# A change to a kernel

A Trainium2 kernel in raw Bass. Each change is traced through the code before it is run; then its result is given, and at the end why.

## The inputs

From the reference program:

~~~python
D_MODEL = 1024
BATCH = 1
SEQ = 512
DEPTH = 1
DEC_BATCH = 8
DEC_SEQ = 1
PAST_LEN = 4096
PAGE_SIZE = 128
D_MIX = D_MODEL
D_SSM = D_MIX // 2
D_GMLP = D_MIX - D_SSM
SSM_GROUP = 16
N_SSM_GROUPS = D_SSM // SSM_GROUP
SSM_STATE = 64
CHUNK = 128
N_GMLP_HEADS = 4
GMLP_HEAD = D_GMLP // N_GMLP_HEADS
N_EXPERT_GROUPS = 4
EXPERTS_PER_GROUP = 8
N_EXPERTS = N_EXPERT_GROUPS * EXPERTS_PER_GROUP
TOP_K_INNER = 2
D_EXPERT = D_MODEL // 2
D_IN = 2 * D_SSM + 2 * D_GMLP
EPS = 1e-6
DT_MIN = 1e-3
DT_MAX = 1e-1
kernel_name = 'hymba_s5_gmlp_hmoe_step'
~~~

The reference program's inputs, by name, type and shape:

~~~text
x_prompt: float32 [1, 512, 1024]
x_sample: float32 [8, 1, 1024]
state_ssm_re: float32 [1, 8, 32, 64]
state_ssm_im: float32 [1, 8, 32, 64]
norm1_g: float32 [1, 1024]
w_in: float32 [1, 1024, 2048]
lam_re: float32 [1, 32, 64]
lam_im: float32 [1, 32, 64]
log_dt: float32 [1, 32]
ssm_b_re: float32 [1, 32, 64, 16]
ssm_b_im: float32 [1, 32, 64, 16]
ssm_c_re: float32 [1, 32, 16, 64]
ssm_c_im: float32 [1, 32, 16, 64]
ssm_d: float32 [1, 32, 16]
gmlp_norm_g: float32 [1, 4, 128]
gmlp_w_s: float32 [1, 4, 128, 128]
gmlp_b_s: float32 [1, 4, 128]
out_norm_ssm_g: float32 [1, 512]
out_norm_gmlp_g: float32 [1, 512]
w_out: float32 [1, 1024, 1024]
norm2_g: float32 [1, 1024]
w_router_group: float32 [1, 1024, 4]
b_router_group: float32 [1, 4]
w_router_expert: float32 [1, 1024, 32]
b_router_expert: float32 [1, 32]
w_gate: float32 [1, 32, 1024, 512]
w_up: float32 [1, 32, 1024, 512]
w_down: float32 [1, 32, 512, 1024]
final_norm_g: float32 [1024]
~~~

## The kernel

This version passes the check below. Parts that the changes do not touch are left out, as marked.

~~~python
import math
from contextlib import ExitStack
import concourse.bass as bass
from concourse import mybir
D = 1024
DS = 512
NP_, NS = 512, 8
NTOK = NP_ + NS
NT = 5
ROWS = [128, 128, 128, 128, NS]
KD = D // 128
NQ, NST = 16, 128
T = 4
NB = NP_ // T
UC = NB + 2 * NS
YC = NB + NS
NH, CH = 4, 128
NG, EPG, NE = 4, 8, 32
DE = 512
C = 64
MAXT = -(-NTOK // C)
NX = 2 * NTOK // (C + 1)
NTL = NE + NX + 1
NSLOT, UNIT = 6, 4096
EPS = 1e-6
INVALID = 4000
TWO_PI = 2.0 * math.pi
MAGIC = 12582912.0
# ... lines 29 to 32 left out
def build(nc, a, o):
    f32, i32, bf16 = mybir.dt.float32, mybir.dt.int32, mybir.dt.bfloat16
    ALU, ACT, AX = mybir.AluOpType, mybir.ActivationFunctionType, mybir.AxisListType
    ctx = ExitStack()
    with ctx:
        def sb(name, shape, dt=f32):
            return ctx.enter_context(nc.sbuf_tensor(name, shape, dt))
# ... lines 40 to 46 stand in the diff
        def view(at, *shape):
            n = math.prod(shape)
            v = arena[:, at:at + n]
            names = "abcde"[:len(shape)]
            if len(shape) == 1:
                return v
            return v.rearrange(f"p ({' '.join(names)}) -> p {' '.join(names)}",
                               **dict(zip(names, shape)))
# ... lines 55 to 62 left out
        U = view(9280, NQ, UC)
        VH = view(11584, 2, NQ, UC)
        PTst = view(11584, NQ, 2, T, 32)
        T4 = view(16192, 4, 1024)
        uT = slot(3, 4, NTOK)
        sigT = view(20288, 4, NTOK)
        prod1 = view(20288, NQ, T, 16)
        prod2 = view(10560, NQ, T, 16)
        prodq1 = view(9280, NQ, 5, 16)
        sq = view(20288, 4, NTOK)
        vb = view(22368, 4, DS)
        vbs = view(24416, DS)
        PT = slot(3, NQ, 2, NST)
        rot = slot(4, 2, NQ, NB)
# ... lines 77 to 88 left out
        x2 = view(4160, NT, D)
        hn2 = view(9280, 2, D)
        hn2T = view(11328, KD, 128)
        g2b = view(12352, D)
        gfb = view(13376, D)
        xg = view(14400, 2, D)
        xgT = view(16448, 2, KD, C)
        hT = view(17472, 2, 4, C)
# ... lines 97 to 103 stand in the diff
        lT = sb("lT", [128, 3, NQ])
        sc = sb("sc", [128, 16, NQ])
        Lp = sb("Lp", [128, 2, NQ, 5])
# ... lines 107 to 120 left out
        ss = sb("ss", [128, 4, 8])
        def small(at, *shape):
            return view(22368 + at, *shape)
        LG = small(0, NT, 36)
        eqb = small(180, NT, 32)
        cand = small(340, NT, 32)
        oh1 = small(500, NT, 32)
        oh2 = small(660, NT, 32)
        el2 = small(820, NT, 32)
# ... lines 130 to 136 stand in the diff
        xhh = view(11840, DE)
# ... lines 138 to 143 stand in the diff
        trib = sb("trib", [128, 128], bf16)
        oneb = sb("oneb", [128, 128], bf16)
# ... lines 146 to 153 stand in the diff
        igx = small(1684, 2)[0:C].bitcast(i32)
        ones = sb("ones", [128, 2])
        sqb = view(11584, 4, NTOK)
        srow = view(13700, NTOK)[0:64]
        rab = sb("rab", [128, 5, 2])
        tsm = view(16192, 4, 512)[0:NS]
        psA = ctx.enter_context(nc.psum_tensor("psA", [128, 4, 512], f32))
        psB = ctx.enter_context(nc.psum_tensor("psB", [128, 4, 512], f32))
        x_in = [sem(f"x_in{t}") for t in range(NT)]
        w_full = [sem(f"w_full{s}") for s in range(NSLOT)]
        lam_in, bc_in, c_in, h0_in, ws_in, misc_in, g1_in, gf_in = map(
            sem, "lam_in bc_in c_in h0_in ws_in misc_in g1_in gf_in".split())
        st_out = sem("st_out")
        consts, zs_zero, u_zero, ws_masked, pool_step = map(
            sem, "consts zs_zero u_zero ws_masked pool_step".split())
        dve_step, act_step = sem("dve_step"), sem("act_step")
        lraw_rdy, lam_ps, small_ps, small_ev = map(
            sem, "lraw_rdy lam_ps small_ps small_ev".split())
        xsq, ms_rdy, rms_rdy, rstd_rdy, x_scaled, xT_ps, hn_copied = map(
            sem, "xsq ms_rdy rms_rdy rstd_rdy x_scaled xT_ps hn_copied".split())
        pre_v, pre_a = sem("pre_v"), sem("pre_a")
        lp_rdy, qt_rdy, rot_rdy, ptst_rdy = map(sem, "lp_rdy qt_rdy rot_rdy ptst_rdy".split())
        xa_ps, u_copied, zp_ps, zs_copied, zT_ps, zT_used = map(
            sem, "xa_ps u_copied zp_ps zs_copied zT_ps zT_used".split())
        in_ps, in_ev = sem("in_ps"), sem("in_ev")
        pt_ps, pt_copied, m_ps, m_copied, v_ps, v_copied = map(
            sem, "pt_ps pt_copied m_ps m_copied v_ps v_copied".split())
        turned_im, scanned, h_rdy, hout_ps, hout_copied = map(
            sem, "turned_im scanned h_rdy hout_ps hout_copied".split())
# ... lines 183 to 205 stand in the diff
        w_gate_v = a["w_gate"][0].rearrange("e (p k) n -> e p (k n)", p=128)
        w_up_v = a["w_up"][0].rearrange("e (p k) n -> e p (k n)", p=128)
# ... lines 208 to 227 left out
        def _(sp):
# ... lines 229 to 238 left out
            sp.dma_start(g1[:, :], a["norm1_g"][0].rearrange("(p k) -> p k", k=KD)).then_inc(g1_in, 16)
# ... lines 240 to 254 left out
            sp.dma_start(gmg[:, :], a["gmlp_norm_g"].rearrange("o h d -> o (h d)").to_broadcast([128, DS])).then_inc(misc_in, 16)
            sp.dma_start(bsb[:, :, :].rearrange("p h i -> p (h i)"), a["gmlp_b_s"].rearrange("o h i -> o (h i)").to_broadcast([128, DS])).then_inc(misc_in, 16)
            sp.dma_start(w00[:, :, 0:1], a["gmlp_w_s"][:, :, 0, 0:1].to_broadcast([128, NH, 1]), allow_slow_non_contiguous=True).then_inc(misc_in, 16)
            sp.dma_start(w00[:, :, 1:2], a["gmlp_b_s"][:, :, 0:1].to_broadcast([128, NH, 1]), allow_slow_non_contiguous=True).then_inc(misc_in, 16)
# ... lines 259 to 267 left out
            for j, src in enumerate((hout[0:NQ, 0, :], hout[NQ:2 * NQ, 0, :], hout[:, 1, :], hout[:, 2, :])):
                sp.dma_start(o[2 + j][0].rearrange("b (q g) s -> (b q) (g s)", g=2), src).then_inc(st_out, 16)
            sp.wait_ge(y_ps, 4)
            for t in range(NT):
                sp.dma_start(x2[0:ROWS[t], t, :], xsrc(t)).then_inc(x_in[t], 16)
            sp.wait_ge(zT_ps, 4)
            unit(0, (ring[:, 0, :], w_gate_v[1]))
            sp.wait_ge(st_out, 16 * 5)
            sp.wait_ge(yb_rdy, 5)
            sp.wait_ge(sq_rdy, 9)
            for s, w in zip(EXP_SLOTS[0], (w_gate_v, w_up_v, w_down_v)):
                unit(s, (ring[:, s, :], w[0]))
            for n, t in enumerate(ORDER):
                sp.wait_ge(hn2_rdy, n + 1)
                sp.dma_start(hn2_d[t * 128:t * 128 + ROWS[t], :], hn2[0:ROWS[t], n % 2, :]).then_inc(hn2_out[n % 2], 16)
# ... lines 283 to 286 left out
            with sp.Fori(0, (NE - 2) // 2) as i:
                for u in range(2):
                    e = i * 2 + 2 + u
                    g, up, dn = EXP_SLOTS[u]
                    sp.wait_ge(gu_used, i * 2 + u + 1)
                    sp.dma_start(ring[:, g, :], w_gate_v[bass.ds(e, 1)].rearrange("e p n -> p (e n)")).then_inc(w_full[g], 16)
                    sp.dma_start(ring[:, up, :], w_up_v[bass.ds(e, 1)].rearrange("e p n -> p (e n)")).then_inc(w_full[up], 16)
                    sp.wait_ge(dn_ps, i * 2 + u + 1)
                    sp.dma_start(ring[:, dn, :], w_down_v[bass.ds(e, 1)].rearrange("e p n -> p (e n)")).then_inc(w_full[dn], 16)
# ... lines 296 to 306 stand in the diff
                sp.dma_start(dst, x2[0:ROWS[t], t, :]).then_inc(f_out, 16)
            sp.wait_ge(f_out, 16 * NT)
        @block.scalar
        def _(act):
            A = nc.scalar.activation
            steps = [0]
            def link(ins):
                steps[0] += 1
                ins.then_inc(act_step, 1)
                act.wait_ge(act_step, steps[0])
            act.wait_ge(ms_rdy, 1)
            junk = [view(D * t, D) if t < 4 else view(20288, D) for t in range(NT)]
            for t in range(NT):
                act.wait_ge(x_in[t], 16)
                A(junk[t][0:ROWS[t]], xrow(t), ACT.Square, accum_out=st[0:ROWS[t], t:t + 1]).then_inc(xsq, 1)
            act.wait_ge(ms_rdy, 2)
            A(st[:, 8:13], st[:, 8:13], ACT.Sqrt).then_inc(rms_rdy, 1)
            act.wait_ge(rstd_rdy, 1)
            for t in range(NT):
                A(xrow(t), xrow(t), ACT.Copy, scale=st[0:ROWS[t], 16 + t:17 + t]).then_inc(x_scaled, 1)
# ... lines 327 to 330 left out
            A(sc[:, 3, :], sc[:, 0, :], ACT.Exp, scale=4.0).then_inc(pre_a, 1)
            A(sc[:, 4, :], sc[:, 2, :], ACT.Sin).then_inc(pre_a, 1)
            A(sc[:, 5, :], sc[:, 2, :], ACT.Sin, scale=0.5).then_inc(pre_a, 1)
# ... lines 334 to 338 left out
            def u_copy(ql, e):
                src = psB[32 * ql:32 * ql + 32, :, :].rearrange("p m (b j) -> p j m b", j=T)[:, 3 - e]
                dst = U[32 * e:32 * e + 32, :, 0:NB].rearrange("p (m l) b -> p l m b", l=4)[:, ql]
                return dst, src
            act.wait_ge(zs_zero, 1)
            sample_copy(0)
            act.wait_ge(xa_ps, 4)
            act.wait_ge(qt_rdy, 1)
            act.wait_ge(ptst_rdy, 1)
            for e in range(T):
                for ql in range(2):
                    ins = A(*u_copy(ql, e), ACT.Copy)
            ins.then_inc(u_copied, 1)
            sample_copy(1)
            for m in range(4):
                act.wait_ge(in_ps, m + 1)
                if m == 0:
                    act.wait_ge(ptst_rdy, 1)
                A(sigT[:, m, 0:NP_], psA[:, 2 + m % 2, :], ACT.Sigmoid).then_inc(in_ev, 1)
            act.wait_ge(zT_ps, 2)
            A(sigT[:, :, NP_:NTOK], psA[:, 1, 0:32].rearrange("p (m n) -> p m n", m=4), ACT.Sigmoid).then_inc(zT_used, 1)
            for g in range(8):
                act.wait_ge(pt_ps, g + 1)
                A(PT[:, 2 * g:2 * g + 2, :, :].rearrange("p q r s -> p (q r s)"), psB[:, g % 4, :], ACT.Copy).then_inc(pt_copied, 1)
            def v_gelu(c):
                act.wait_ge(in_ps, 5 + c)
                A(vb[:, c, :], psA[:, 2 + c % 2, :], ACT.Gelu).then_inc(in_ev, 1)
            sample_copy(2)
            act.wait_ge(qt_rdy, 1)
            v_gelu(0)
            for w in range(4):
                for r in range(2):
                    act.wait_ge(v_ps, 2 * w + r + 1)
                    A(VH[:, r, 4 * w:4 * w + 4, :], by_pair(psB)[:, 4 * r:4 * r + 4, 0:UC], ACT.Copy).then_inc(v_copied, 1)
# ... lines 373 to 379 stand in the diff
                if m == 3:
                    act.wait_ge(gq, 1)
                    A(st[:, 24:44], st[:, 24:44], ACT.Sqrt).then_inc(gr, 1)
# ... lines 383 to 385 left out
            A(uT[:, :, NP_:NTOK], psA[:, 1, 0:32].rearrange("p (m n) -> p m n", m=4), ACT.Gelu).then_inc(zT_used, 1)
            for ql in range(4):
# ... lines 388 to 394 left out
                A(mixT[32 * ql:32 * ql + 32, 0:4, NP_:NTOK], src, ACT.Gelu).then_inc(y_ev, 1)
            for m in range(4):
                act.wait_ge(ya_rdy, m + 1)
                A(sq[:, m, :], sigT[:, m, :], ACT.Square).then_inc(sq_rdy, 1)
            for h in range(NH):
                act.wait_ge(yb_rdy, h + 1)
                A(sqb[:, h, 0:NP_], uT[:, h, 0:NP_], ACT.Square).then_inc(sq_rdy, 1)
            act.wait_ge(yb_rdy, 5)
            A(sqb[:, :, NP_:NTOK], uT[:, :, NP_:NTOK], ACT.Square).then_inc(sq_rdy, 1)
            act.wait_ge(sum_ps, 1)
            A(srow[0:1, 0:NP_], psA[0:1, 2, :], ACT.Copy)
            A(srow[32:33, 0:NP_], psA[32:33, 2, :], ACT.Copy)
            A(srow[0:1, NP_:NTOK], psA[0:1, 3, 0:NS], ACT.Copy)
            A(srow[32:33, NP_:NTOK], psA[32:33, 3, 0:NS], ACT.Copy).then_inc(srow_rdy, 1)
            act.wait_ge(rab_ps, 1)
            act.dma_start(g2b, a["norm2_g"].to_broadcast([128, D])).then_inc(rest_in, 16)
            act.dma_start(gfb, a["final_norm_g"].unsqueeze(0).to_broadcast([128, D])).then_inc(rest_in, 16)
            act.dma_start(wr[:, :, 0:NG], a["w_router_group"][0].rearrange("(p k) n -> p k n", k=KD)).then_inc(rest_in, 16)
            act.dma_start(wr[:, :, NG:], a["w_router_expert"][0].rearrange("(p k) n -> p k n", k=KD)).then_inc(rest_in, 16)
            act.dma_start(brb[:, 0:NG], a["b_router_group"].to_broadcast([128, NG])).then_inc(rest_in, 16)
            act.dma_start(brb[:, NG:], a["b_router_expert"].to_broadcast([128, NE])).then_inc(rest_in, 16)
            act.wait_ge(rab_ms, 1)
            A(rab[:, :, :], rab[:, :, :], ACT.Sqrt).then_inc(rab_rt, 1)
            def norm2(n, t):
                r = ROWS[t]
                if n >= 2:
# ... lines 421 to 428 stand in the diff
                ps = (psB, psA)[t % 2]
                A(hn2T[:, :, 0:r], ps[:, 0:2, :].rearrange("p a (b n) -> p (a b) n", n=128)[:, :, 0:r], ACT.Copy).then_inc(hn2T_ev, 1)
            for n in range(3):
                norm2(n, n)
                if n:
                    hn2T_copy(n - 1, n - 1)
            act.wait_ge(o_ps, 4)
            for g in range(4):
                ins = A(tsm[:, g, :], psA[32 * g:32 * g + NS, 3, :], ACT.Copy, scale=rab[32 * g:32 * g + NS, 4, 0:1])
            ins.then_inc(o_sc, 1)
            norm2(3, 4)
            hn2T_copy(2, 2)
            hn2T_copy(3, 4)
            norm2(4, 3)
            hn2T_copy(4, 3)
            act.wait_ge(ex_in, 1)
# ... lines 445 to 451 stand in the diff
                A(sg[64:128, u, :], ps[0:64, 1, :], ACT.Silu).then_inc(sg_rdy, 1)
                if not first:
# ... lines 454 to 456 left out
                with act.If(x0 < x1), act.Fori(x0, x1) as x:
# ... lines 458 to 460 left out
                    A(xhT, other[:, 2, 0:256].rearrange("p (k c) -> p k c", k=4), ACT.Copy).then_inc(xx_hTev, 1)
                    act.wait_ge(xx_dn, x + 1)
                    A(xyst[0:C, 0:512], other[0:64, 0, :], ACT.Copy).then_inc(xx_y0, 1)
            def tail(s, n_stored, u):
                ps = (psA, psB)[u]
                act.wait_ge(hT_ps, s + 1)
                A(hT[:, u, :, :], ps[:, 2, 0:256].rearrange("p (k c) -> p k c", k=4), ACT.Copy).then_inc(hT_ev, 1)
                act.wait_ge(dn_ps, s + 1)
                stored(act, n_stored, u)
                A(yst[0:C, u, 0:512], ps[0:64, 3, :], ACT.Copy).then_inc(y0_ev, 1)
# ... lines 471 to 473 left out
            with act.Fori(1, NE // 2 - 1) as i:
                tile_step(i * 2 + 1, i, 1)
                tile_step(i * 2 + 2, i, 0)
            tile_step(NE - 1, NE // 2 - 1, 1)
            tail(NE - 1, NE // 2 - 1, 1)
# ... lines 479 to 487 stand in the diff
            steps = [0]
            def link(ins):
                steps[0] += 1
                ins.then_inc(dve_step, 1)
                dve.wait_ge(dve_step, steps[0])
            def tt(out, x, y, op):
# ... lines 494 to 499 stand in the diff
                               ldt[32:48, :].unsqueeze(2).to_broadcast([NQ, 2, 64])))
# ... lines 501 to 503 left out
            V.tensor_scalar(st[:, 8:13], st[:, 0:5], 1.0 / D, EPS, ALU.mult, ALU.add).then_inc(ms_rdy, 1)
# ... lines 505 to 509 left out
            for t in range(NT):
                dve.wait_ge(xT_ps, t + 1)
# ... lines 512 to 572 left out
                    V.tensor_copy(CT[64 * par:64 * par + 64, r], src)
            V.tensor_copy(WT[:, :, :].rearrange("p h i -> p (h i)"), psA[:, 1, :])
            V.tensor_copy(h0T[:, :, :, :].rearrange("p r n q -> p (r n q)"), psA[:, 0, 0:256]).then_inc(small_ev, 1)
            dve.wait_ge(consts, 2)
            Lb = lambda r: Lp[:, r, :, 0:T].unsqueeze(3).to_broadcast([128, NQ, T, 16])
            Bx = lambda r: Bc[:, r].unsqueeze(2).to_broadcast([128, NQ, T, 16])
            for r in range(2):
                link(tt(prod1, Lb(0), Bx(r), ALU.mult))
                link(tt(prod2, Lb(1), Bx(1 - r), ALU.mult))
# ... lines 582 to 586 left out
            V.memset(c[8], 0.0).then_inc(ptst_rdy, 1)
            def u_copy(ql, e):
                src = psB[32 * ql:32 * ql + 32, :, :].rearrange("p m (b j) -> p j m b", j=T)[:, 3 - e]
                dst = U[32 * e:32 * e + 32, :, 0:NB].rearrange("p (m l) b -> p l m b", l=4)[:, ql]
                return dst, src
            dve.wait_ge(xa_ps, 4)
            dve.wait_ge(qt_rdy, 1)
            for e in range(T):
                for ql in range(2, 4):
                    ins = V.tensor_copy(*u_copy(ql, e))
            ins.then_inc(u_copied, 1)
            dve.wait_ge(u_zero, 1)
# ... lines 599 to 661 left out
            V.tensor_scalar(st[:, 24:44], st[:, 24:44], 1.0 / 128, EPS, ALU.mult, ALU.add).then_inc(gq, 1)
# ... lines 663 to 672 left out
            tt(vsT, vsT, w00[:, :, 1:2].to_broadcast([128, NH, NS]), ALU.add).then_inc(hout_copied, 1)
# ... lines 674 to 678 left out
            for h in range(NH):
                yb, ub = mixT[:, 4 + h, 0:NP_], uT[:, h, 0:NP_]
                dve.wait_ge(s_ps, h + 1)
# ... lines 682 to 687 left out
            tt(mixT[:, 4:8, NP_:NTOK], ubs, gab[:, 4:8].unsqueeze(2).to_broadcast([128, NH, NS]), ALU.mult).then_inc(yb_rdy, 1)
            dve.wait_ge(rab_ps, 1)
# ... lines 690 to 693 left out
            link(ins)
# ... lines 695 to 707 stand in the diff
                                       ALU.mult, ALU.mult).then_inc(hn2_rdy, 1)
            def logits(n, t):
                r = ROWS[t]
                dve.wait_ge(lg_ps, n + 1)
                tt(LG[0:r, t, :], (psB, psA)[t % 2][0:r, 2, 0:36], brb[0:r], ALU.add).then_inc(lg_ev, 1)
# ... lines 713 to 734 left out
            R = lambda j: rs[:, j, :]
            def b(ap, n):
                return ap.unsqueeze(2).to_broadcast([128, NT, n])
            iota = iof[:, :].unsqueeze(1)
            def first_max(x, m, oh, n, scr):
                link(V.tensor_reduce(m, x, AX.X, ALU.max))
                link(tt(scr, x, b(m, n), ALU.is_ge))
                link(V.scalar_tensor_tensor(scr, scr, -1000.0, iota[:, :, 0:n].to_broadcast([128, NT, n]), ALU.mult, ALU.add))
                link(V.tensor_reduce(R(15), scr, AX.X, ALU.min))
# ... lines 744 to 751 stand in the diff
            link(V.tensor_reduce(R(1), cand[:, :, 0:NG], AX.X, ALU.add))
            link(V.reciprocal(R(2), R(1)))
            link(V.tensor_scalar(eqb[:, :, 0:NG], ohg, -1.0, BIG, ALU.add, ALU.mult))
# ... lines 755 to 759 left out
            tt(R(9), R(4), R(3), ALU.subtract).then_inc(ex_in, 1)
            link(tt(eqb, oh1, oh2, ALU.add))
            V.tensor_copy(ohb[:, :, :], eqb).then_inc(oh_rdy, 1)
            dve.wait_ge(ex_out, 2)
            link(V.tensor_scalar(R(10), R(9), 1.0, None, ALU.add))
# ... lines 765 to 805 stand in the diff
            def tail(s, n_stored, u):
                dve.wait_ge(dn_ps, s + 1)
                stored(dve, n_stored, u)
                V.tensor_copy(yst[0:C, u, 512:1024], (psA, psB)[u][64:128, 3, :]).then_inc(y1_ev, 1)
            def tile_step(s, i, u, first=False, last=False):
# ... lines 811 to 819 left out
                with dve.If(x0 < x1), dve.Fori(x0, x1) as x:
# ... lines 821 to 825 left out
                    V.tensor_copy(xyst[0:C, 512:1024], other[64:128, 0, :]).then_inc(xx_y1, 1)
# ... lines 827 to 830 left out
            with dve.Fori(1, NE // 2 - 1) as i:
                tile_step(i * 2 + 1, i, 1)
# ... lines 833 to 847 stand in the diff
                                       ALU.mult, ALU.mult).then_inc(f_done, 1)
        @block.gpsimd
        def _(pool):
            G = nc.gpsimd
            steps = [0]
            def link(ins):
                steps[0] += 1
                ins.then_inc(pool_step, 1)
                pool.wait_ge(pool_step, steps[0])
            def tt(out, x, y, op):
                return G.tensor_tensor(out, x, y, op)
# ... lines 859 to 863 left out
            for j in range(4):
                ins = G.tensor_copy(sel[32 * j:32 * j + NS, :], ident[32 * j:32 * j + NS, 32 * j:32 * j + NS])
            link(ins)
            G.memset(trib[:, :], 1.0).then_inc(consts, 1)
            link(G.memset(PTst, 0.0))
            link(G.memset(QT, 0.0))
            G.memset(MT, 0.0).then_inc(consts, 1)
# ... lines 871 to 884 stand in the diff
            pool.wait_ge(small_ev, 2)
            Lb = lambda r: Lp[:, r].unsqueeze(3).to_broadcast([128, NQ, 5, 16])
            Cx = lambda r: CT[:, r].unsqueeze(2).to_broadcast([128, NQ, 5, 16])
            QTe = QT.rearrange("p q r (e n) -> p q r e n", e=5)
            for r in range(2):
# ... lines 890 to 893 left out
                for g in range(2):
                    h = slice(64 * g, 64 * g + 64)
                    ins = tt(QTe[h, :, r, :, 16 * g:16 * g + 16], prodq1[h], prodq2[h], ALU.subtract)
                link(ins)
            G.memset(fx[:, :], 1.0).then_inc(qt_rdy, 1)
            pool.wait_ge(ptst_rdy, 1)
            G.memset(U[:, :, NB:UC], 0.0).then_inc(u_zero, 1)
            m_r, m_i = T4[:, 2, 0:NQ], T4[:, 2, NQ:2 * NQ]
            s1, s2 = T4[:, 2, 2 * NQ:3 * NQ], T4[:, 2, 3 * NQ:4 * NQ]
            def cmul(o_r, o_i, a_r, a_i, b_r, b_i, t1, t2):
                link(tt(t1, a_i, b_i, ALU.mult))
                link(tt(t2, a_r, b_r, ALU.mult))
                link(tt(o_r, t2, t1, ALU.subtract))
# ... lines 907 to 917 left out
            G.memset(fx[:, :], 1.0).then_inc(rot_rdy, 1)
            for h in range(2):
# ... lines 920 to 922 left out
                if h:
                    pool.wait_ge(h_rdy, 1)
# ... lines 925 to 941 stand in the diff
                return G.indirect_dma_start(out=dst, out_offset=None, in_=hn2_d[:, :],
                                            in_offset=bass.IndirectOffsetOnAxis(ap=rows_ap, axis=0),
                                            bounds_check=NTOK - 1, oob_is_err=False)
            def scatter(src, rows_ap):
                return G.indirect_dma_start(out=y2_d[:, :], out_offset=bass.IndirectOffsetOnAxis(ap=rows_ap, axis=0),
# ... lines 947 to 953 stand in the diff
                wait_before(ig_rdy, s + 1)
                gather(xg[0:C, u, :], ig[:, u:u + 1]).then_inc(xg_in[u], 16)
            def store(s, n_stored, u):
                stored(pool, n_stored, u)
                G.tensor_copy(isc[:, u:u + 1], tbl[:, bass.ds(s, 1), 1]).then_inc(is_rdy, 1)
                wait_before(y0_ev, s + 1)
                pool.wait_ge(y1_ev, s + 1)
                pool.wait_ge(is_rdy, s + 1)
                scatter(yst[0:C, u, :], isc[:, u:u + 1]).then_inc(y_out[u], 16)
            def fetch_further(x):
                G.tensor_copy(igx[:, :], tbl[:, bass.ds(x + NE, 1), :].rearrange("c t w -> c (t w)")).then_inc(xx_ig, 1)
                wait_before(xx_ig, x + 1)
                gather(xxg[0:C, :], igx[:, 0:1]).then_inc(xx_in, 16)
            def tile_step(s, i, u, first=False, last=False, ahead=True):
# ... lines 968 to 974 left out
                with pool.If(x0 < x1), pool.Fori(x0, x1) as x:
                    wait_before(xx_y0, x + 1)
                    pool.wait_ge(xx_y1, x + 1)
                    scatter(xyst[0:C, :], igx[:, 1:2]).then_inc(xx_out, 16)
# ... lines 979 to 996 left out
            tile_step(NE - 3, NE // 2 - 2, 1)
# ... lines 998 to 1003 stand in the diff
                return nc.tensor.matmul(out, lhsT, rhs, start=start, stop=stop, skip_group_check=True)
# ... lines 1005 to 1011 left out
            for t in range(NT):
# ... lines 1013 to 1023 left out
                ins.then_inc(xT_ps, 1)
# ... lines 1025 to 1153 left out
            def router(n, t):
# ... lines 1155 to 1167 left out
                ins.then_inc(lg_ps, 1)
# ... lines 1169 to 1179 left out
            ins.then_inc(sum_ps, 1)
            pe.wait_ge(srow_rdy, 1)
# ... lines 1182 to 1187 left out
            ins.then_inc(rab_ps, 1)
            pe.wait_ge(rab_ms, 1)
            out_proj(1, 1)
            pe.wait_ge(rest_in, 16 * 6)
# ... lines 1192 to 1204 left out
            pe.wait_ge(oh_rdy, 1)
            for t in range(NT):
                out = psA[0:ROWS[t], 0, 32 * t:32 * t + 32]
                for s in range(t):
                    mm(out, oneb[:, 0:ROWS[t]], ohb[:, s, :], s == 0, False)
                mm(out, trib[0:ROWS[t], 0:ROWS[t]], ohb[0:ROWS[t], t, :], t == 0, True)
            for t in range(NT):
# ... lines 1212 to 1217 stand in the diff
                    ins = tr(out[:, C * k:C * k + C], cols[:, k])
# ... lines 1219 to 1234 left out
            def wait_before(signal, count):
                count = count if isinstance(count, int) else pe.to_reg(count)
                pe.wait_ge(slot_rdy, 1)
                pe.wait_ge(signal, count)
            def tile_step(s, i, u, first=False, last=False):
# ... lines 1240 to 1248 left out
                if not last:
                    wait_before(xg_in[1 - u], (i + 1 + u) * 16)
                    x_T(other[:, 0, :], xg[0:C, 1 - u, :]).then_inc(xgT_ps, 1)
# ... lines 1252 to 1258 left out
                with pe.If(x0 >= x1):
                    pe.drain().then_inc(gu_used, 1)
# ... lines 1261 to 1309 left out
~~~

## The check

Each version is built for the chip and then run in the instruction-level simulator with its race detector on. The run must end, and the outputs must be finite and agree with the reference within bounds. A version can fail by a data race, a semaphore race, a deadlock, NaN or inf, wrong values, a read of memory that it has not written, or a refusal by the build. The simulator fills memory that was never written with NaN and refuses most reads of bytes that still belong to an earlier tile. The race detector takes semaphore waits and drains, with what follows from them, as order. Queue order serves between TensorE's matmuls and transposes, except in the row-tile case below; on another engine it does not order a compute instruction's write after an earlier compute instruction's read, whatever the distance. It also counts as data races, when nothing orders them, two engines on one PSUM bank and 32-partition quadrant, reads included; two matmuls from different row tiles of one tiling mode into one bank and quadrant; and two Pool instructions in which different Q7 cores both read or both write the same 16 partitions, the cores being counted from each operand's start partition. A wait on an engine's compute instruction covers its earlier compute instructions. Most reads of SBUF or PSUM bytes last written under another tensor's name are refused, padding included.

## Change 1, to the kernel above

~~~diff
--- before.py
+++ after.py
@@ -40,7 +40,6 @@
         def sem(name):
             return ctx.enter_context(nc.semaphore(name))
         hn2_d = nc.dram_tensor("hn2_d", (NTOK, D), f32, kind="Internal").ap()
-        tbl_d = nc.dram_tensor("tbl_d", (C * NTL, 2), i32, kind="Internal").ap()
         y2_d = nc.dram_tensor("y2_d", (2 * NTOK, D), f32, kind="Internal").ap()
         ring = sb("ring", [128, NSLOT, UNIT])
         arena = sb("arena", [128, 24928])
@@ -97,7 +96,7 @@
         sg = view(17984, 2, DE)
         hh = view(19008, 2, DE)
         yst = view(0, 2, D)
-        yin = view(20288, 2, 2, D)
+        yin = ring[:, 0:3, :].rearrange("p s (c n) -> p (s c) n", n=D)
         ident = sb("ident", [128, 128])
         sel = sb("sel", [128, NS])
         ldt = sb("ldt", [48, 2])
@@ -130,7 +129,6 @@
         pre = small(980, NT, 32)
         wr = small(1140, KD, 36)
         brb = small(1428, 36)
-        invt = arena[0:C, 24416:24416 + 2 * NTL].bitcast(i32)
         xxg = view(9280, D)
         xyst = view(10304, D)
         xsg = view(11328, DE)
@@ -138,6 +136,14 @@
         xxgT = view(12352, KD, C)
         xhT = view(12864, 4, C)
         rs = small(1496, 16, NT)
+        oh12 = small(500, 2 * NT, 32)
+        prod12 = view(16448, 2 * NT, 32)
+        rs12 = view(16800, 8, 2 * NT)
+        row_oh = view(16960, 2 * NT, C)
+        tile_oh = view(17600, 2 * NT, NTL)
+        entry = view(18100, 2 * NT, NTL, 2)
+        vals = view(19100, 2, NT, 2)
+        iot = view(19136, C)
         cw = small(2160, 2, NT)
         fx = sb("fx", [128, NT])
         ohb = sb("ohb", [128, NT, 32], bf16)
@@ -146,8 +152,7 @@
         cnt = sb("cnt", [128, 48])
         iof = cnt[:, 0:32]
         xb = sb("xb", [1, NE + 1], i32)
-        sloti = sb("sloti", [128, 2, NT], i32)
-        rows = sb("rows", [128, NT, 2, 2], i32)
+        epsc = sb("epsc", [128, 1])
         tbl = small(1576, NTL, 2)[0:C].bitcast(i32)
         ig = small(1680, 2)[0:C].bitcast(i32)
         isc = small(1682, 2)[0:C].bitcast(i32)
@@ -183,23 +188,23 @@
         y_ps, y_ev, ya_rdy, s_ps, yb_rdy, vbn, sq_rdy, yb_added = map(
             sem, "y_ps y_ev ya_rdy s_ps yb_rdy vbn sq_rdy yb_added".split())
         gq, gr = sem("gq"), sem("gr")
-        sum_ps, srow_rdy, rab_ps, rab_ms, rab_rt, rab_rdy = map(
-            sem, "sum_ps srow_rdy rab_ps rab_ms rab_rt rab_rdy".split())
+        sum_ps, srow_rdy, rab_ps, rab_ms, rab_rt = map(
+            sem, "sum_ps srow_rdy rab_ps rab_ms rab_rt".split())
         o_ps, o_ev, o_sc = sem("o_ps"), sem("o_ev"), sem("o_sc")
-        n2sq, n2ms, n2rt, hn2_rdy, rest_in, hn2T_ps, hn2T_ev, lg_ps, lg_ev = map(
-            sem, "n2sq n2ms n2rt hn2_rdy rest_in hn2T_ps hn2T_ev lg_ps lg_ev".split())
+        n2sq, n2rt, hn2_rdy, rest_in, hn2T_ps, hn2T_ev, lg_ps, lg_ev = map(
+            sem, "n2sq n2rt hn2_rdy rest_in hn2T_ps hn2T_ev lg_ps lg_ev".split())
         hn2_out = [sem(f"hn2_out{u}") for u in range(2)]
-        ex_in, ex_out, oh_rdy, pre_ps, slot_rdy, rows_rdy, tbl_init, tbl_set, xg_zero, inv_rdy = map(
-            sem, "ex_in ex_out oh_rdy pre_ps slot_rdy rows_rdy tbl_init tbl_set xg_zero inv_rdy".split())
-        gu_used, tbl_in, ig_rdy, is_rdy = map(sem, "gu_used tbl_in ig_rdy is_rdy".split())
+        ex_in, ex_out, oh_rdy, pre_ps, slot_rdy, tbl_ps, tbl_rdy, iota_rdy, vals_rdy = map(
+            sem, "ex_in ex_out oh_rdy pre_ps slot_rdy tbl_ps tbl_rdy iota_rdy vals_rdy".split())
+        gu_used, ig_rdy, is_rdy = map(sem, "gu_used ig_rdy is_rdy".split())
         xx_ig, xx_in, xx_T, xx_Tev, xx_gu, xx_sg, xx_h, xx_hT, xx_hTev, xx_dn, xx_y0, xx_y1, xx_out = map(
             sem, ("xx_ig xx_in xx_T xx_Tev xx_gu xx_sg xx_h xx_hT xx_hTev xx_dn xx_y0 xx_y1 xx_out").split())
         xg_in = [sem(f"xg_in{u}") for u in range(2)]
         y_out = [sem(f"y_out{u}") for u in range(2)]
         xgT_ps, xgT_ev, gu_ps, sg_rdy, h_done, hT_ps, hT_ev, dn_ps, y0_ev, y1_ev = map(
             sem, "xgT_ps xgT_ev gu_ps sg_rdy h_done hT_ps hT_ev dn_ps y0_ev y1_ev".split())
-        y_in = [sem(f"y_in{u}") for u in range(2)]
-        f_sum, f_sq, f_ms, f_rt, f_done, f_out = map(sem, "f_sum f_sq f_ms f_rt f_done f_out".split())
+        y_in = [sem(f"y_in{t}") for t in range(NT)]
+        f_first, f_sum, f_rt, f_done, f_out = map(sem, "f_first f_sum f_rt f_done f_out".split())
         block = ctx.enter_context(nc.Block())
         w_in_q = a["w_in"][0].rearrange("(p k) n -> p k n", k=KD)
         w_out_v = a["w_out"][0].rearrange("(k p) n -> p k n", p=128)
@@ -296,11 +301,9 @@
             for u in range(2):
                 sp.wait_ge(y_out[u], 16 * NE // 2)
             for t in range(NT):
-                if t >= 2:
-                    sp.wait_ge(f_done, t - 1)
                 for c in range(2):
                     r0 = c * NTOK + t * 128
-                    sp.dma_start(yin[0:ROWS[t], t % 2, c, :], y2_d[r0:r0 + ROWS[t], :]).then_inc(y_in[t % 2], 16)
+                    sp.dma_start(yin[0:ROWS[t], 2 * t + c, :], y2_d[r0:r0 + ROWS[t], :]).then_inc(y_in[t], 16)
             for t in range(NT):
                 sp.wait_ge(f_done, t + 1)
                 dst = o[0][0, t * 128:(t + 1) * 128, :] if t < 4 else o[1].rearrange("b l d -> (b l) d")
@@ -373,7 +376,6 @@
             for c in range(1, 4):
                 v_gelu(c)
             act.wait_ge(zT_ps, 3)
-            act.wait_ge(tbl_init, 16)
             A(vbs[0:NS], psA[0:NS, 1, :], ACT.Gelu).then_inc(zT_used, 1)
             sample_copy(3)
             for m in range(4):
@@ -421,8 +423,8 @@
                     act.wait_ge(hn2_out[n % 2], 16 * (n // 2))
                 act.wait_ge(o_ev, n + 1)
                 A(hn2[0:r, n % 2, :], x2[0:r, t, :], ACT.Square, accum_out=ss[0:r, 0, t:t + 1]).then_inc(n2sq, 1)
-                act.wait_ge(n2ms, n + 1)
-                A(ss[0:r, 1, t:t + 1], ss[0:r, 1, t:t + 1], ACT.Sqrt).then_inc(n2rt, 1)
+                act.wait_ge(n2sq, n + 1)
+                A(ss[0:r, 1, t:t + 1], ss[0:r, 0, t:t + 1], ACT.Sqrt, scale=1.0 / D, bias=epsc[0:r, :]).then_inc(n2rt, 1)
             def hn2T_copy(n, t):
                 act.wait_ge(hn2T_ps, n + 1)
                 r = ROWS[t]
@@ -445,7 +447,7 @@
             A(cand[:, :, 0:NG], cand[:, :, 0:NG], ACT.Exp).then_inc(ex_out, 1)
             act.wait_ge(ex_in, 2)
             A(rs[:, 9, :], rs[:, 9, :], ACT.Exp).then_inc(ex_out, 1)
-            act.wait_ge(slot_rdy, 1)
+            act.wait_ge(tbl_rdy, 1)
             def tile_step(s, i, u, first=False, last=False):
                 ps, other = (psA, psB)[u], (psA, psB)[1 - u]
                 act.wait_ge(gu_ps, s + 1)
@@ -479,9 +481,8 @@
             for t in range(NT):
                 r = ROWS[t]
                 act.wait_ge(f_sum, t + 1)
-                A(yin[0:r, t % 2, 0, :], x2[0:r, t, :], ACT.Square, accum_out=fx[0:r, t:t + 1]).then_inc(f_sq, 1)
-                act.wait_ge(f_ms, t + 1)
-                A(ss[0:r, 2, t:t + 1], ss[0:r, 2, t:t + 1], ACT.Sqrt).then_inc(f_rt, 1)
+                link(A(yin[0:r, 2 * t, :], x2[0:r, t, :], ACT.Square, accum_out=fx[0:r, t:t + 1]))
+                A(ss[0:r, 2, t:t + 1], fx[0:r, t:t + 1], ACT.Sqrt, scale=1.0 / D, bias=epsc[0:r, :]).then_inc(f_rt, 1)
         @block.vector
         def _(dve):
             V = nc.vector
@@ -494,6 +495,7 @@
                 return V.tensor_tensor(out, x, y, op)
             V.memset(st[:, :], 1.0).then_inc(ms_rdy, 1)
             V.memset(rab[:, :, :], 1.0)
+            V.memset(epsc[:, :], EPS)
             link(V.memset(ss[:, :, :], 1.0))
             dve.wait_ge(lam_in, 48)
             link(V.tensor_copy(lraw[32:48, :].rearrange("q (g s) -> q g s", g=2),
@@ -695,13 +697,10 @@
             V.tensor_scalar(rab[:, :, :], rab[:, :, :], 1.0 / DS, EPS, ALU.mult, ALU.add).then_inc(rab_ms, 1)
             dve.wait_ge(rab_rt, 1)
             link(V.reciprocal(rab[:, :, :], rab[:, :, :]))
-            V.memset(c[9], 0.0).then_inc(rab_rdy, 1)
             dve.wait_ge(rest_in, 16 * 6)
             V.memset(LG, 0.0)
             def normed(n, t):
                 r = ROWS[t]
-                dve.wait_ge(n2sq, n + 1)
-                V.tensor_scalar(ss[0:r, 1, t:t + 1], ss[0:r, 0, t:t + 1], 1.0 / D, EPS, ALU.mult, ALU.add).then_inc(n2ms, 1)
                 dve.wait_ge(n2rt, n + 1)
                 link(V.reciprocal(ss[0:r, 3, t:t + 1], ss[0:r, 1, t:t + 1]))
                 V.scalar_tensor_tensor(hn2[0:r, n % 2, :], x2[0:r, t, :], ss[0:r, 3, t:t + 1], g2b[0:r],
@@ -744,8 +743,7 @@
                 link(tt(oh, scr, b(R(15), n), ALU.is_equal))
             gl, el = LG[:, :, 0:NG], LG[:, :, NG:]
             ohg = oh1[:, :, 0:NG]
-            dve.wait_ge(inv_rdy, 1)
-            link(V.memset(c[9], 0.0))
+            dve.wait_ge(iota_rdy, 1)
             first_max(gl, R(0), ohg, NG, eqb[:, :, 0:NG])
             tt(cand[:, :, 0:NG], gl, b(R(0), NG), ALU.subtract).then_inc(ex_in, 1)
             dve.wait_ge(ex_out, 1)
@@ -765,41 +763,42 @@
             link(V.reciprocal(R(10), R(10)))
             link(tt(cw[:, 0, :], R(10), R(2), ALU.mult))
             link(tt(cw[:, 1, :], cw[:, 0, :], R(9), ALU.mult))
+            both = [128, 2 * NT, NE]
+            W = lambda j: rs12[:, j, :]
+            link(tt(prod12, oh12, iota.to_broadcast(both), ALU.mult))
+            link(V.tensor_reduce(W(0), prod12, AX.X, ALU.add))
+            ones_row, xt, xs, d = (eqb[:, m, :] for m in range(4))
+            link(V.memset(ones_row, 1.0))
             dve.wait_ge(pre_ps, 1)
-            link(V.tensor_copy(pre, psA[:, 0, 0:NT * NE].rearrange("p (t e) -> p t e", t=NT)))
-            cn, xt, xs = eqb[:, 0, :], eqb[:, 1, :], eqb[:, 2, :]
-            link(V.tensor_copy(cn, psA[:, 1, 0:NE]))
-            link(V.tensor_scalar(xt, cn, float(C), None, ALU.is_gt))
-            for m in range(2, MAXT):
-                link(V.scalar_tensor_tensor(xt, cn, float(C * m), xt, ALU.is_gt, ALU.add))
-            link(V.memset(cn, 1.0))
-            link(V.tensor_tensor_scan(xs, cn, xt, 0.0, ALU.mult, ALU.add))
-            link(V.memset(xb[0:1, 0:1], 0))
-            link(V.tensor_copy(xb[0:1, 1:NE + 1], xs[0:1]))
-            link(tt(xs, xs, xt, ALU.subtract))
-            for j, oh in enumerate((oh1, oh2)):
-                link(tt(cand, oh, pre, ALU.mult))
-                link(V.tensor_reduce(R(11), cand, AX.X, ALU.add))
-                link(tt(cand, oh, iota.to_broadcast([128, NT, NE]), ALU.mult))
-                link(V.tensor_reduce(R(12), cand, AX.X, ALU.add))
-                link(tt(cand, oh, xs.unsqueeze(1).to_broadcast([128, NT, NE]), ALU.mult))
-                link(V.tensor_reduce(R(14), cand, AX.X, ALU.add))
-                link(V.tensor_scalar(R(13), R(11), float(C), None, ALU.is_ge))
-                link(V.tensor_scalar(R(5), R(11), float(C), None, ALU.is_ge))
-                for m in range(2, MAXT):
-                    link(V.scalar_tensor_tensor(R(13), R(11), float(C * m), R(13), ALU.is_ge, ALU.add))
-                link(V.scalar_tensor_tensor(R(14), R(14), float(NE - 1), R(13), ALU.add, ALU.add))
-                link(tt(R(14), R(14), R(12), ALU.subtract))
-                link(tt(R(14), R(14), R(5), ALU.mult))
-                link(tt(R(14), R(14), R(12), ALU.add))
-                link(V.scalar_tensor_tensor(R(11), R(13), float(-C), R(11), ALU.mult, ALU.add))
-                link(V.scalar_tensor_tensor(R(11), R(11), float(NTL), R(14), ALU.mult, ALU.add))
-                link(V.tensor_copy(sloti[:, j, :], R(11)))
-            dve.wait_ge(hn2_out[0], 48)
-            dve.wait_ge(hn2_out[1], 32)
-            link(V.memset(xxg, 0.0))
-            V.memset(xg, 0.0).then_inc(slot_rdy, 1)
-            dve.wait_ge(slot_rdy, 1)
+            link(tt(prod12.rearrange("p (j t) e -> p j (t e)", j=2), oh12.rearrange("p (j t) e -> p j (t e)", j=2),
+                    psA[:, 0, 0:NT * NE].unsqueeze(1).to_broadcast([128, 2, NT * NE]), ALU.mult))
+            link(V.tensor_reduce(W(1), prod12, AX.X, ALU.add))
+            link(V.tensor_scalar(xt, psA[:, 1, 0:NE], 1.0 / C, -(C / 2 + 0.5) / C, ALU.mult, ALU.add))
+            link(V.tensor_scalar(xt, xt, MAGIC, None, ALU.add))
+            link(V.tensor_scalar(xt, xt, -MAGIC, 0.0, ALU.add, ALU.max))
+            link(V.tensor_tensor_scan(xs, ones_row, xt, 0.0, ALU.mult, ALU.add))
+            V.memset(xb[0:1, 0:1], 0)
+            V.tensor_copy(xb[0:1, 1:NE + 1], xs[0:1])
+            link(tt(d, xs, xt, ALU.subtract))
+            link(tt(d, d, iof, ALU.subtract))
+            link(tt(prod12, oh12, d.unsqueeze(1).to_broadcast(both), ALU.mult))
+            link(V.tensor_reduce(W(2), prod12, AX.X, ALU.add))
+            link(V.tensor_scalar(W(3), W(1), 1.0 / C, -(C / 2 - 0.5) / C, ALU.mult, ALU.add))
+            link(V.tensor_scalar(W(3), W(3), MAGIC, None, ALU.add))
+            link(V.tensor_scalar(W(3), W(3), -MAGIC, None, ALU.add))
+            link(V.scalar_tensor_tensor(W(4), W(3), float(-C), W(1), ALU.mult, ALU.add))
+            link(V.scalar_tensor_tensor(W(5), W(2), float(NE - 1), W(3), ALU.add, ALU.add))
+            link(V.scalar_tensor_tensor(W(5), W(3), 1.0, W(5), ALU.min, ALU.mult))
+            link(tt(W(5), W(5), W(0), ALU.add))
+            dve.wait_ge(vals_rdy, 1)
+            tt(row_oh, iot.unsqueeze(1).to_broadcast([128, 2 * NT, C]), W(4).unsqueeze(2).to_broadcast([128, 2 * NT, C]), ALU.is_equal)
+            link(tt(tile_oh, iot[:, 0:NTL].unsqueeze(1).to_broadcast([128, 2 * NT, NTL]),
+                    W(5).unsqueeze(2).to_broadcast([128, 2 * NT, NTL]), ALU.is_equal))
+            for w in range(2):
+                ins = tt(entry[:, :, :, w], tile_oh, vals.rearrange("p j t w -> p (j t) w")[:, :, w:w + 1].to_broadcast([128, 2 * NT, NTL]), ALU.mult)
+            ins.then_inc(slot_rdy, 1)
+            dve.wait_ge(tbl_ps, 1)
+            V.tensor_scalar(tbl.rearrange("c t w -> c (t w)"), psA[0:C, 2, 0:2 * NTL], float(INVALID), None, ALU.add).then_inc(tbl_rdy, 1)
             def xT_copy(s, u):
                 dve.wait_ge(xgT_ps, s + 1)
                 V.tensor_copy(xgT[:, u].rearrange("p k c -> p (k c)"), (psA, psB)[u][:, 0, :]).then_inc(xgT_ev, 1)
@@ -833,15 +832,17 @@
                 tile_step(i * 2 + 2, i, 0)
             tile_step(NE - 1, NE // 2 - 1, 1, last=True)
             tail(NE - 1, NE // 2 - 1, 1)
-            for t in range(NT):
+            def add_second(t):
                 r = ROWS[t]
-                dve.wait_ge(y_in[t % 2], 32 * (t // 2 + 1))
-                for j in range(2):
-                    link(V.scalar_tensor_tensor(x2[0:r, t, :], yin[0:r, t % 2, j, :], cw[0:r, j, t:t + 1], x2[0:r, t, :],
-                                                ALU.mult, ALU.add))
-                V.memset(c[9], 0.0).then_inc(f_sum, 1)
-                dve.wait_ge(f_sq, t + 1)
-                V.tensor_scalar(ss[0:r, 2, t:t + 1], fx[0:r, t:t + 1], 1.0 / D, EPS, ALU.mult, ALU.add).then_inc(f_ms, 1)
+                dve.wait_ge(y_in[t], 32)
+                dve.wait_ge(f_first, t + 1)
+                V.scalar_tensor_tensor(x2[0:r, t, :], yin[0:r, 2 * t + 1, :], cw[0:r, 1, t:t + 1], x2[0:r, t, :],
+                                       ALU.mult, ALU.add).then_inc(f_sum, 1)
+            add_second(0)
+            for t in range(NT):
+                if t + 1 < NT:
+                    add_second(t + 1)
+                r = ROWS[t]
                 dve.wait_ge(f_rt, t + 1)
                 link(V.reciprocal(ss[0:r, 3, t:t + 1], ss[0:r, 2, t:t + 1]))
                 V.scalar_tensor_tensor(x2[0:r, t, :], x2[0:r, t, :], ss[0:r, 3, t:t + 1], gfb[0:r],
@@ -871,14 +872,10 @@
             pool.wait_ge(ws_in, 16)
             G.affine_select(out=Ws, in_=Ws, compare_op=ALU.is_ge, fill=0.0, base=0,
                             pattern=[[0, NH], [-1, 128]], channel_multiplier=1).then_inc(ws_masked, 1)
-            link(G.memset(invt, INVALID))
-            pool.dma_start(tbl_d.rearrange("(p r) w -> p (r w)", p=C), invt).then_inc(tbl_init, 16)
             G.memset(oneb[:, :], 1.0)
             G.affine_select(out=trib[:, :], in_=trib[:, :], compare_op=ALU.is_gt, fill=0.0, base=0,
                             pattern=[[1, 128]], channel_multiplier=-1)
-            G.iota(rows[:, :, :, 0], [[128, NT], [0, 2]], base=0, channel_multiplier=1)
-            G.iota(rows[:, :, :, 1], [[128, NT], [NTOK, 2]], base=0, channel_multiplier=1)
-            G.iota(iof, [[1, 32]], base=0, channel_multiplier=0, allow_small_or_imprecise_dtypes=True).then_inc(inv_rdy, 1)
+            G.iota(iof, [[1, 32]], base=0, channel_multiplier=0, allow_small_or_imprecise_dtypes=True).then_inc(iota_rdy, 1)
             pool.wait_ge(xT_ps, NT)
             G.memset(zs, 0.0).then_inc(zs_zero, 1)
             pool.wait_ge(lp_rdy, 1)
@@ -925,17 +922,14 @@
                 link(tt(S(2), q8(VH[:, 1])[:, :, 0:NB], q8(rot[:, 0]), ALU.mult))
                 link(tt(S(3), q8(VH[:, 0])[:, :, 0:NB], q8(rot[:, 1]), ALU.mult))
                 tt(S(2), S(2), S(3), ALU.subtract).then_inc(turned_im, 1)
-            pool.wait_ge(slot_rdy, 1)
-            pool.wait_ge(tbl_init, 16)
-            for t in range(NT):
-                for j in range(2):
-                    r = ROWS[t]
-                    G.indirect_dma_start(out=tbl_d[:, :], out_offset=bass.IndirectOffsetOnAxis(ap=sloti[0:r, j, t:t + 1], axis=0),
-                                         in_=rows[0:r, t, j, :], in_offset=None).then_inc(tbl_set, 16)
-            pool.wait_ge(tbl_set, 16 * 2 * NT)
-            pool.dma_start(tbl[:, :, :].rearrange("c t w -> c (t w)"),
-                           tbl_d.rearrange("(c t) w -> c (t w)", c=C)).then_inc(tbl_in, 16)
-            pool.wait_ge(tbl_in, 16)
+            pool.wait_ge(h_rdy, 2)
+            G.iota(iot, [[1, C]], base=0, channel_multiplier=0, allow_small_or_imprecise_dtypes=True)
+            for j in range(2):
+                for w in range(2):
+                    ins = G.iota(vals[:, j, :, w], [[128, NT]], base=w * j * NTOK - INVALID, channel_multiplier=1,
+                                 allow_small_or_imprecise_dtypes=True)
+            ins.then_inc(vals_rdy, 1)
+            pool.wait_ge(tbl_rdy, 1)
             pool.wait_ge(hn2_out[0], 48)
             pool.wait_ge(hn2_out[1], 32)
             def gather(dst, rows_ap):
@@ -947,7 +941,7 @@
                                             in_=src, in_offset=None, bounds_check=2 * NTOK - 1, oob_is_err=False)
             def wait_before(signal, count):
                 count = count if isinstance(count, int) else pool.to_reg(count)
-                pool.wait_ge(tbl_in, 16)
+                pool.wait_ge(tbl_rdy, 1)
                 pool.wait_ge(signal, count)
             def fetch(s, u):
                 G.tensor_copy(ig[:, u:u + 1], tbl[:, bass.ds(s, 1), 0]).then_inc(ig_rdy, 1)
@@ -998,6 +992,11 @@
             tile_step(NE - 2, NE // 2 - 2, 0, ahead=False)
             tile_step(NE - 1, NE // 2 - 1, 1, last=True, ahead=False)
             store(NE - 1, NE // 2 - 1, 1)
+            for t in range(NT):
+                r = ROWS[t]
+                pool.wait_ge(y_in[t], 32)
+                G.scalar_tensor_tensor(x2[0:r, t, :], yin[0:r, 2 * t, :], cw[0:r, 0, t:t + 1], x2[0:r, t, :],
+                                       ALU.mult, ALU.add).then_inc(f_first, 1)
         @block.tensor
         def _(pe):
             def mm(out, lhsT, rhs, start, stop):
@@ -1212,6 +1211,11 @@
                 ins = mm(psA[:, 1, 0:NE], oneb[0:ROWS[t], :], ohb[0:ROWS[t], t, :], t == 0, t == NT - 1)
             ins.then_inc(pre_ps, 1)
             pe.wait_ge(slot_rdy, 1)
+            for n in range(2 * NT):
+                r = ROWS[n % NT]
+                ins = mm(psA[0:C, 2, 0:2 * NTL], row_oh[0:r, n, :], entry[0:r, n].rearrange("p t w -> p (t w)"), n == 0, n == 2 * NT - 1)
+            ins.then_inc(tbl_ps, 1)
+            pe.wait_ge(tbl_rdy, 1)
             def x_T(out, x):
                 cols = x.rearrange("p (m k) -> p k m", k=KD)
                 for k in range(KD):
~~~

### Trace

1. The hunks, in order.
- `tbl_d`, `invt`, `sloti` and `rows` go. `epsc` [128,1] comes.
- `yin` moves to `ring[:, 0:3, :]`, 12 rows of 1024.
- New arena views: `oh12`, `prod12`, `rs12`, `row_oh`, `tile_oh`, `entry`, `vals`, `iot`.
- Semaphores: `rab_rdy`, `n2ms`, `rows_rdy`, `tbl_init`, `tbl_set`, `tbl_in`, `xg_zero`, `inv_rdy`, `f_sq`, `f_ms` go; `tbl_ps`, `tbl_rdy`, `iota_rdy`, `vals_rdy`, `f_first` come; `y_in` becomes one per tile.
- SP: `yin` loads lose their `f_done` wait.
- ACT: the `tbl_init` wait goes; Sqrt folds in scale and `epsc`; the gate becomes `tbl_rdy`; the final norm is linked.
- DVE: memset of `epsc`; the `c[9]` memsets go; slot arithmetic is batched; the zeroing of `xg` and `xxg` goes; `tbl` is written from `psA` bank 2; `add_second` is new.
- Pool: iotas into `iot` and `vals`; the table DMAs go; first final addition.
- PE: ten matmuls into `psA[0:C, 2, 0:98]`.

2. Arena layout. NX = 1040 // 65 = 16, so NTL = 49. `prod12` is 16448–16768, `rs12` 16800–16880, `row_oh` 16960–17600, `tile_oh` 17600–18090, `entry` 18100–19080, `vals` 19100–19120, `iot` 19136–19200. They are disjoint. They lie under T4, `tsm`, `xgT`, `hT`, `sg` and `hh`. The last four are first written after `tbl_rdy`, which follows `tbl_ps`, hence after PE has read `row_oh` and `entry`.

3. Is the early Pool write into T4 plane 2 ordered? Pool does `wait_ge(h_rdy, 2)` first. Its own second pass writes the planes only after `h_rdy` 1, so count 2 plays the same part for the second half. The DVE lines that raise `h_rdy` are left out; nothing printed contradicts it.

4. Tile arithmetic. `xt` is round((n−32.5)/64), floored at 0: n = 0 gives 0, 64 gives round(0.492) = 0, 65 gives 1, 128 gives 1, 129 gives 2. `W(3)` is round((k−31.5)/64): 0 gives 0, 63 gives 0, 64 gives 1. `W(4)` is the row within the tile. `W(5)` is min(W3,1)·(start − e + 31 + W3) + e, so k = 64 lands on tile 32 + start and k < 64 on tile e. This equals the old formula.

5. Table values. `vals` holds 128t + p − 4000, plus 520 for j = 1, w = 1. Each (row, tile) pair receives one entry, and adding 4000 restores the index. Empty places give 4000, beyond both bounds, so the gather or scatter skips them. `n = j*NT + t` agrees between `oh12`, `vals` and PE's `ROWS[n % NT]`.

6. The matmul group. `n == 0` starts and `n == 9` stops. The Trainium skill's PSUM page says the start flag clears bits in the whole bank over the written quadrants. Bank 2's earlier logits were read before `slot_rdy`, which PE awaits. DVE reads after `tbl_ps`, and PE goes on after `tbl_rdy`. All operands start at partition 0, so no second row position appears. This closes.

7. Does dropping the `xg` and `xxg` zeroing expose NaN? `xg` covers 14400–16448, written as VH up to 16192 and as T4 plane 0 beyond. `xxg` covers `hn2`'s first half, whose partitions 0–63 are written. All are arena bytes written earlier with finite values, so stale rows are finite, and their outputs are skipped by the scatter. Pool still waits `hn2_out` 48 and 32 before gathering. No NaN source here.

8. `yin` in `ring`. Indices reach 9, in slot 2. SP waits `y_out` at 256 on both sides. Pool issues its last store only after its extra-tile scatters have waited on `xx_y0` and `xx_y1`, so PE is done with the weights. `y_in[t]` reaches 32 with two DMAs.

9. The final chain for t = 0, 2, 4: Pool waits `y_in[t]`, then raises `f_first`; DVE waits t+1 and raises `f_sum`; ACT squares into `yin[2t]`, links, and raises `f_rt`; DVE scales. Each access to `x2[t]` is ordered. DVE runs one tile ahead without waiting on itself, so no cycle arises. `epsc` is memset before a linked DVE step early on, and ACT reads it after later DVE signals.

10. Which order went with the removed DVE memsets? The one before `rab_rdy` came after an already linked reciprocal, and the printed lines show no waiter. The ones in the final loop are replaced by increments on the real work.

11. The remaining one is `link(V.memset(c[9], 0.0))` just before `first_max`. `logits` ends with `tt(LG[0:r, t, :], ...).then_inc(lg_ev, 1)`, an unlinked DVE write. `first_max(gl, ...)` starts with `V.tensor_reduce(m, x, AX.X, ALU.max)` reading `LG[:, :, 0:NG]`. Before the change, DVE waited for the memset's `dve_step` increment, and a wait on a later instruction covers the logits writes. Is another order left? The replacement is `dve.wait_ge(iota_rdy, 1)`, raised by Pool early in the kernel; it says nothing about LG.

12. Does DVE queue order serve? The Trainium skill's VectorE page says the drain does not make a same-engine read after write safe, and asks for a semaphore or an intervening DVE op. The check's detector counts only waits and drains. The linked reciprocal inside `normed` can cover earlier logits, but not the last one if it comes after. Lines 713 to 734, with the calls of `logits`, are left out; a `lg_ev` wait by DVE could stand there. No printed line shows one, and the old fence stood exactly at this place.

13. Other neighbours: `entry` for w = 0 is covered by the increment on w = 1; `row_oh` by the linked `tile_oh`; the `xb` writes by the linked `d`. `G.scalar_tensor_tensor` has only SBUF operands, and the Trainium skill does not say that Pool lacks it. No fault follows from these.

14. Weighing: values, table, bounds and final chain hold. The one access left without a printed order is the first reduction over LG after the last logits addition, met before the routing arithmetic. The forecast is a DVE read-after-write data race on `LG`, with the reservation that an unseen wait could close it.

Verdict before the run: it fails with a data race (chance of passing: 42 in 100).

### Result

The version was refused by the build.

~~~text
ValueError: I-2777: Engine Pool is invalid for TensorScalarPtr instruction. Must be DVE. A scalar_tensor_tensor runs only on the Vector engine (DVE), and the compiler refuses the program. Use nc.vector.scalar_tensor_tensor
  line 1311, in kernel: build(nc, args, outs)
  line 850, in build: @block.gpsimd
  line 998, in _: G.scalar_tensor_tensor(x2[0:r, t, :], yin[0:r, 2 * t, :], cw[0:r, 0, t:t + 1], x2[0:r, t, :],
~~~

## Trying a fix

The build refuses line 998, in the Pool block opened at line 850: `G.scalar_tensor_tensor` becomes a TensorScalarPtr instruction, and the message allows that only on DVE. The change set it off by giving the first final addition, `x2 + yin * cw`, to Pool; step 13 looked at this call and wrongly dismissed it. The check of the build comes before any run, so the message says nothing about races. The repair can form the product and the sum from instructions that Pool already uses, and must still raise `f_first` five times. Two `tensor_tensor` calls do it: the first scales `yin[2t]` in place by the broadcast weight, the second adds it to `x2`. The sum reads what the product wrote, so a `link` or an explicit drain must stand between them. Moving the work to DVE would undo the split. No other printed Pool line uses this call.

~~~diff
--- before.py
+++ after.py
@@ -996,6 +996,6 @@
                 r = ROWS[t]
                 pool.wait_ge(y_in[t], 32)
-                G.scalar_tensor_tensor(x2[0:r, t, :], yin[0:r, 2 * t, :], cw[0:r, 0, t:t + 1], x2[0:r, t, :],
-                                       ALU.mult, ALU.add).then_inc(f_first, 1)
+                link(tt(yin[0:r, 2 * t, :], yin[0:r, 2 * t, :], cw[0:r, 0, t:t + 1].to_broadcast([r, D]), ALU.mult))
+                tt(x2[0:r, t, :], x2[0:r, t, :], yin[0:r, 2 * t, :], ALU.add).then_inc(f_first, 1)
         @block.tensor
         def _(pe):
~~~

Pool already runs `tensor_tensor` with broadcast inputs, so the refusal should go. ACT overwrites `yin[2t]` only after `f_sum`, which follows `f_first`, so the in-place product is ordered. `link` adds five counts to `pool_step`; that is safe if no left-out runtime loop links. The larger risk is a fault that the refusal hid, above all the unlinked `LG` addition of step 11, whose cover may stand in left-out lines. Passing is somewhat more likely than not. Chance of passing: 66 in 100.

The patched version failed with a data race.

~~~text
RaceCondition: Single-core race (core 0)
READ(arena) without proper synchronization with prior op WRITE(arena) which is DVE instruction #259, but this READ is only synchronized with DVE instructions through #258.
Prior Instruction I-1188 : DVE TensorTensor wait:S[lg_ps]>=4 out=[dt.float32@arena_set+22512:[[24928, 8], [1, 36]]] in=[dt.float32@psB_set+1024:[[2048, 8], [1, 36]], dt.float32@arena_set+23796:[[24928, 8], [1, 36]]] op=AluOpType.add  update:S[lg_ev]++1
Current Instruction I-1192 : DVE TensorReduce wait:S[iota_rdy]>=1 out=[dt.float32@arena_set+23864:[[24928, 128], [1, 5]]] in=[dt.float32@arena_set+22368:[[24928, 128], [36, 5], [1, 4]]] op=AluOpType.max axis=AxisListType.X  update:S[dve_step]++1
~~~

### A second try, on top of the first

The run shows that the first cause and patch held: the kernel now builds, and a fault that the refusal hid shows, the one of step 11. The write is I-1188, DVE #259: the logits addition for n = 3, t = 4, since 22512 = 22368 + 4·36. The read is I-1192, the first `V.tensor_reduce` of `first_max`, over all five tiles of `LG`; its DVE order ends at #258. The change removed the linked `c[9]` memset whose wait covered the additions, and `iota_rdy` from Pool covers none of them. The last call, n = 4 for t = 3, needs the same cover. Each printed addition raises `lg_ev` by 1, five in all, so a DVE wait for 5 before `first_max` orders every `LG` write without the dummy memset. `el` is read from the same tiles and is covered too.

~~~diff
--- before.py
+++ after.py
@@ -745,4 +745,5 @@
             ohg = oh1[:, :, 0:NG]
             dve.wait_ge(iota_rdy, 1)
+            dve.wait_ge(lg_ev, NT)
             first_max(gl, R(0), ohg, NG, eqb[:, :, 0:NG])
             tt(cand[:, :, 0:NG], gl, b(R(0), NG), ALU.subtract).then_inc(ex_in, 1)
~~~

The five increments belong to DVE instructions issued before the wait and fed by `lg_ps`, so it ends without a new cycle, and no `LG` write stays uncovered. The count rests on no left-out line also raising `lg_ev`, which is likely. What remains is a further fault behind this one: the stale rows in `xg`, the slot views, the table matmuls and the final chain have not been reached. Their printed orders recount well, so a pass is more likely than not. Chance of passing: 77 in 100.

The patched version passed the check.

The last run confirms both patches together: the Pool split builds, and with the wait on `lg_ev` no race is reported; the patched version was not run on a chip. No run tested the Pool split's values alone. It cures both faults and keeps the change, giving up the fused instruction for two linked ones. The "five in all" rests on left-out calls of `logits`. A linked DVE step before `first_max` would also have served.

## Why change 1 failed

Two rules decide. By the build's message, a `scalar_tensor_tensor` runs only on the Vector engine. Before the change the final sum stood in the DVE block as `V.scalar_tensor_tensor`, so the rule was met. Second, by the Trainium skill's VectorE page, a DVE read of what an earlier DVE instruction wrote is not safe by queue order alone, and the check takes only waits and drains as order. A wait on a semaphore whose increment does not follow the write, as `iota_rdy` from Pool does not, gives none.

On a chip. The build refuses this version, so no program exists and nothing reaches a chip.

The trace in hindsight. Step 13 went wrong. It checked that the operands of `G.scalar_tensor_tensor` lie in SBUF, but took it for granted that the engine accepts the instruction, and closed with "No fault follows from these". The printed code gave a warning: every other printed `scalar_tensor_tensor` is on `V`, while Pool's printed compute is memset, copy, iota, select and `tensor_tensor`. A refusal precedes any race, so the verdict missed the first result.

Steps 11 and 12 were right to suspect `LG`: once the version built, the detector named that very pair of a write and a read, and no unseen wait closed it. The reservation in steps 12 and 14 can therefore be dropped.

The arithmetic of step 4 and the layout of step 2 recount correctly.

To carry over. When a change moves an operation to another engine's queue, check first that this engine takes that instruction: a `scalar_tensor_tensor` is refused on Pool, whatever its operands' memory. When it removes a linked dummy instruction, list the earlier writes that its wait covered and see that each that is still read has another order.
